# A transformer block with retention, windowed attention, memory cross-attention and gated FFN

A Trainium2 kernel in Tile, and a series of changes to it. Each change is traced through the code, then its result is given.

The kernel runs 1024 sequence tokens and 64 sample tokens through projections, retention, windowed attention, cross-attention and a gated feed-forward part, passing intermediates between phases through DRAM scratch tensors such as `d_qkv`, `d_mix` and `d_op`. `split` turns a float32 operand into a high and a low F32R part, and `mm3` or `multiply` adds three matmuls per product in PSUM. Many large products go through `strassen`, which forms four output quarters from seven products P1 to P7 (without P2 and P4 when `part` is set), or through `plain`, which forms them from eight. ScalarE and VectorE evacuate the results and, with GpSimd, combine them, while `run_later` and the generator `filler` place deferred work between matmuls. Slots are given per tag at a tile's first write, and all semaphores come from tracked reads and writes of the tiles.

## The inputs

The reference program's inputs, by name, type and shape:

~~~text
x_prompt: float32 [1, 1024, 1024]
x_sample: float32 [1, 64, 1024]
cache_ret_state: float32 [1, 1, 4, 256, 256]
cache_swa_k: float32 [1, 1, 128, 2, 64]
cache_swa_v: float32 [1, 1, 128, 2, 64]
cache_mem_k: float32 [1, 1, 256, 4, 256]
cache_mem_v: float32 [1, 1, 256, 4, 256]
mem_prompt: float32 [1, 256, 1024]
rel_bias: float32 [32, 16]
g_attn: float32 [1, 1024]
w_in: float32 [1, 1024, 7424]
w_ret_out: float32 [1, 1024, 1024]
w_swa_out: float32 [1, 1024, 1024]
w_mix_out: float32 [1, 1024, 1024]
swa_sinks: float32 [1, 16]
g_cross: float32 [1, 1024]
g_mem: float32 [1, 1024]
w_cq: float32 [1, 1024, 1024]
w_mk: float32 [1, 1024, 1024]
w_mv: float32 [1, 1024, 1024]
w_co: float32 [1, 1024, 1024]
g_ffn: float32 [1, 1024]
w_gate: float32 [1, 1024, 2816]
w_up: float32 [1, 1024, 2816]
w_down: float32 [1, 2816, 1024]
g_final: float32 [1024]
~~~

## The kernel

This version passes the check below. Parts that the changes do not touch are left out, as marked.

~~~python
import math
from contextlib import ExitStack, contextmanager
import numpy as np
import concourse.bacc as bacc
import concourse.bass as bass
import concourse.tile as tile
from concourse import mybir
from concourse.bass_utils import run_bass_kernel_spmd
F32 = mybir.dt.float32
F32R = mybir.dt.float32r
AF = mybir.ActivationFunctionType
ALU = mybir.AluOpType
AX = mybir.AxisListType
PSUM = bass.MemoryType.PSUM
DRAM = bass.MemoryType.DRAM
P = 128
D = 1024
KT = D // P
SEQ = 1024
SMP = 64
T = SEQ + SMP
CH = ((0, 384), (384, 384), (768, 320))
CQ = ((0, 256), (256, 256), (512, 256), (768, 320))
BLK = 256
NBLK = SEQ // BLK
H = 4
NMEM = 256
DFF = 2816
FT = DFF // P
GROUPS = (8, 8, 6)
EPS = 1e-6
NPAIR = 8
NKEY = 192
KC = SEQ + P + SMP
HALF = T // 2
HC = HALF // 2
OPS = ("B11", "T1", "T2", "B21", "T3", "B22", "T4", "B12")
# ... lines 38 to 79 left out
def build(nc, io, decay):
    ctx = ExitStack()
    with tile.TileContext(nc, schedule_with_timeline_sim=True) as tc, ctx:
        Kernel(nc, tc, io, decay).run()
class Ring:
    def __init__(self, pool):
        self.pool, self.next = pool, 0
    def tile(self, name, dt=F32R, slot=None):
        if slot is None:
            slot, self.next = self.next, (self.next + 1) % KT
        return self.pool.tile([P, 2, T], dt, tag=f"slot{slot}", name=name)
class Kernel:
    def __init__(self, nc, tc, io, decay):
        self.nc, self.tc, self.io, self.decay = nc, tc, io, decay
        self.later = []
        self.refill = None
    def load(self, out, in_):
        return self.nc.sync.dma_start(out, in_).ins
    def store(self, out, in_):
        self.nc.sync.dma_start(out, in_)
    def split(self, src, hi, lo):
        self.last_cast = self.nc.scalar.copy(hi, src).ins
        self.nc.vector.tensor_tensor(out=lo, in0=src, in1=hi.bitcast(F32), op=ALU.subtract)
    def unit(self, src, blocks, width=P, room=None):
        return self.unit_parts(self.unit_raw(src, blocks, width, room), blocks, width)
    def unit_raw(self, src, blocks, width=P, room=None):
        raw = room() if room else self.wp.tile([P, 1024], F32, tag="raw", bufs=2, name="raw")
        self.loaded = self.load(raw[:, :blocks * width].rearrange("p (a b) -> p a b", b=width), src)
        return raw
# ... lines 109 to 116 left out
    def new_op(self):
        return self.wp.tile([P, 2, 512], F32R, tag="wq", bufs=self.wbufs, name="wq")
    def mm3(self, ps, wh, wl, xh, xl, start, stop):
        mm = self.nc.tensor.matmul
        mm(ps, wh, xh, start=start, stop=False)
        mm(ps, wh, xl, start=False, stop=False)
        self.last_mm = mm(ps, wl, xh, start=False, stop=stop).ins
    def dense(self, unit, xs, c0, n):
        ps = self.dense_psum()
        nk = len(xs)
# ... lines 127 to 130 left out
    def run_later(self):
        later, self.later = self.later, []
        for f in later:
            f()
    def weight_ops(self, raws, n=512, skip=()):
# ... lines 136 to 139 left out
        w = {}
        def put(name, src):
            if name in skip:
                return
            q = w[name] = self.new_op()
            self.split(src, q[:, 0, :n], q[:, 1, :n])
        tt = nc.gpsimd.tensor_tensor
        put("P1", a11)
        put("P2", a12)
        tt(out=a11, in0=a11, in1=a21, op=sub)
        tt(out=a21, in0=a21, in1=a22, op=add)
        put("P7", a11)
        tt(out=a11, in0=a22, in1=a11, op=sub)
        put("P6", a11)
        put("P5", a21)
        tt(out=a12, in0=a12, in1=a11, op=sub)
        put("P3", a12)
        put("P4", a22)
        return w
    def bank_pair(self):
        return self.ps.tile([P, 2, 512], F32, tag="q", name="pq")
    def multiply(self, ps, w, xs, first=True, last=True):
        mm = self.nc.tensor.matmul
        for k, x in enumerate(xs):
            ks = slice(k * P, (k + 1) * P)
            start, stop = first and k == 0, last and k == len(xs) - 1
            for c in range(2):
                cs = slice(c * HC, (c + 1) * HC)
                mm(ps[:, c, :HC], w[:, 0, ks], x[:, 0, cs], start=start, stop=False)
                mm(ps[:, c, :HC], w[:, 0, ks], x[:, 1, cs], start=False, stop=False)
            for c in range(2):
                self.last_mm = mm(ps[:, c, :HC], w[:, 1, ks], x[:, 0, c * HC:(c + 1) * HC], start=False, stop=stop).ins
        return ps[:, :, :HC]
    def product(self, w, x, name, operand):
        ps = self.multiply(self.bank_pair(), w[name], x[operand])
        if self.refill is not None:
            self.refill(operand)
        return ps
    def plain_weights(self, raws, n=512):
# ... lines 179 to 183 left out
        return w
    def plain(self, w, x, emit, early=None):
        ps = {}
        def part(i, t, j):
            if j == 0:
                ps[i, t] = self.bank_pair()
            return self.multiply(ps[i, t], w[i, j], x[f"B{j + 1}{t + 1}"], j == 0, j == 1)
        for i, t in ((0, 0), (1, 0), (0, 1)):
            part(i, t, 0)
        if early is not None:
            with self.tc.issue_after(self.last_mm):
                early()
        out = [part(i, 0, 1) for i in range(2)]
        out.append(part(0, 1, 1))
        with self.tc.issue_after(self.last_mm):
            self.run_later()
        for (i, t), o in zip(((0, 0), (1, 0), (0, 1)), out):
            emit(i, t, o, None)
        part(1, 1, 0)
        emit(1, 1, part(1, 1, 1), None)
    def strassen(self, w, x, emit, part=False):
        nc = self.nc
        u1, u2, u3, u5 = (self.fp.tile([P, 2, HC], F32, tag=t, bufs=1, name=t) for t in ("u1", "u2", "u3", "u5"))
        add = lambda out, a, b: nc.vector.tensor_tensor(out=out, in0=a, in1=b, op=ALU.add)
        ps = self.product(w, x, "P1", "B11")
        self.run_later()
        nc.scalar.copy(u1, ps)
        emit(0, 0, None if part else self.product(w, x, "P2", "B21"), u1)
        add(u2, self.product(w, x, "P6", "T2"), u1)
        add(u5, self.product(w, x, "P5", "T1"), u2)
        ps = self.product(w, x, "P7", "T3")
        add(u3, ps, u2)
        emit(1, 1, ps, u5)
        emit(0, 1, self.product(w, x, "P3", "B22"), u5)
        emit(1, 0, None if part else self.product(w, x, "P4", "T4"), u3)
    def gained(self, dst, c0, n, src, g, k):
        nc = self.nc
        hi, lo = dst[:, 0, c0:c0 + n], dst[:, 1, c0:c0 + n]
        nc.scalar.mul(hi, src, g[:, k:k + 1])
        nc.vector.scalar_tensor_tensor(lo, src, g[:, k:k + 1], hi.bitcast(F32), ALU.mult, ALU.subtract)
    def add_square(self, acc, src, first, pool, n):
        nc = self.nc
        if first:
            nc.scalar.activation(acc, src, AF.Square)
        else:
            sq = pool.tile([P, 384], F32, tag="sq", bufs=1, name="sq")
            nc.scalar.activation(sq[:, :n], src, AF.Square)
            nc.vector.tensor_tensor(out=acc, in0=acc, in1=sq[:, :n], op=ALU.add)
    def rsqrt(self, out, ps, count, root=None, times=None):
        with self.tc.high_priority():
            self.rsqrt_steps(out, ps, count, root, times)
    def rsqrt_steps(self, out, ps, count, root, times):
        nc = self.nc
        np_, n = out.shape
        v = self.np.tile([P, 16], F32, tag="v", bufs=2, name="rs_v")[:np_, :n]
        t = self.np.tile([P, 16], F32, tag="t", bufs=2, name="rs_t")[:np_, :n]
# ... lines 240 to 247 left out
        if times is not None:
            nc.vector.tensor_tensor(out=out, in0=out, in1=times, op=ALU.mult)
    def token_rstd(self, r, squares, spans, count, root=None, times=None):
        ps = self.norm_psum("pt")
        pv = ps[:, :2 * len(spans)].rearrange("p (t two) -> p t two", two=2)
# ... lines 253 to 256 left out
    def to_rstd(self, out, squares, root=None, times=None):
        self.spread(out, self.some_rstd(squares, root, times))
    def some_rstd(self, squares, root=None, times=None):
        spans = self.spans(squares.shape[1])
        r = self.np.tile([P, 4], F32, tag="r", bufs=2, name="rs_r")[:, :len(spans)]
        self.token_rstd(r, [squares], spans, D, root, times)
        return r
    def spans(self, n):
        return [(min(a, n - P), P) for a in range(0, n, P)]
# ... lines 266 to 273 left out
    def run(self):
        nc, tc, io = self.nc, self.tc, self.io
        with ExitStack() as ctx:
            cp = ctx.enter_context(tc.tile_pool(name="const", bufs=1, reuse_waits="tile"))
            self.np = ctx.enter_context(tc.tile_pool(name="norm", bufs=1, reuse_waits="tile"))
            dp = ctx.enter_context(tc.tile_pool(name="scratch", bufs=1, reuse_waits="tile", space=DRAM))
            self.ident = cp.tile([P, P], F32, name="ident")
            self.ones = cp.tile([P, P], F32, name="ones")
            self.gains = cp.tile([P, 5, KT], F32, name="gains")
            self.load(self.gains, io["g_all"])
            nc.vector.memset(self.ones, 1.0)
            self.rstd = cp.tile([P, T], F32, name="rstd")
            self.root = cp.tile([P, len(CH), 3], F32, name="root")
            self.rtok = cp.tile([P, 9], F32, name="rtok")
            nc.vector.memset(self.rtok, 1.0)
            self.mtok = cp.tile([P, 2], F32, name="mtok")
            self.tab = cp.tile([P, 2, H, 3], F32, name="tab")
            self.tok = cp.tile([P, 3, H, 9], F32, name="tok")
            self.sinks = cp.tile([P, NPAIR], F32, name="sinks")
            self.d_mk = dp.tile([H, P, 2, NMEM], F32, name="d_mk")
            self.d_mv = dp.tile([H, P, 2, NMEM], F32, name="d_mv")
            self.d_ret = dp.tile([KT, P, T], F32, name="d_ret")
            self.d_swa = dp.tile([KT, P, T], F32, name="d_swa")
            self.d_gate = [dp.tile([KT, P, T], F32, name=f"d_gate{i}") for i in range(3)]
            self.d_mix = dp.tile([KT, P, T], F32, name="d_mix")
            self.d_h = [dp.tile([KT, P, T], F32, name=f"d_h{i}") for i in range(2)]
            self.d_op = dp.tile([len(OPS), FT // 2, P, HALF], F32, name="d_op")
            self.d_rb = dp.tile([16, 64 * 256], F32, name="d_rb")
            self.d_qkv = dp.tile([3, KT, P, T], F32, name="d_qkv")
            self.d_skv = dp.tile([2, P, T], F32, name="d_skv")
            self.d_sq = dp.tile([NPAIR // 2, P, 17, 2, 64], F32, name="d_sq")
            with ExitStack() as sctx:
                self.rings = [Ring(sctx.enter_context(tc.tile_pool(name=f"ring{i}", bufs=1, reuse_waits="tile", side="right")))
# ... lines 307 to 310 left out
                with self.weights(6):
# ... lines 312 to 315 left out
                    rp = sctx.enter_context(tc.tile_pool(name="rf", bufs=1, reuse_waits="tile", side="right"))
                    self.rstd_f = rp.tile([P, T], F32, name="rstd_f")
# ... lines 318 to 322 left out
    def weights(self, bufs):
        self.wbufs = bufs
        with ExitStack() as ctx:
            self.wp = ctx.enter_context(self.tc.tile_pool(name="weights", bufs=2, reuse_waits="tile"))
            yield
    @contextmanager
    def plain_psum(self, **where):
        with ExitStack() as ctx:
            pd = ctx.enter_context(self.tc.tile_pool(name="pd", bufs=3, reuse_waits="tile", space=PSUM, **where))
            self.dense_psum = lambda: pd.tile([P, 512], F32, tag="d", name="pd")
            yield
    def new_b12(self, ctx, **where):
        bp = ctx.enter_context(self.tc.tile_pool(name="b12", bufs=1, reuse_waits="tile", **where))
        self.b12 = bp.tile([P, 4, 2, HALF], F32R, name="b12")
    def start_phase(self, ctx):
        nc, tc, io = self.nc, self.tc, self.io
        g = self.gains[:, 0, :]
        xg = self.ring_tiles(0, KT // 2, "xg", F32)
        self.xg = [xg[k // 2][:, k % 2, :] for k in range(KT)]
        self.ops, self.slots = {}, {}
        self.new_b12(ctx)
        sp = ctx.enter_context(tc.tile_pool(name="sp", bufs=1, reuse_waits="tile"))
        self.early = [sp.tile([P, 2, HC], F32, name=f"early{i}") for i in range(4)]
        xr = lambda: sp.tile([P, HALF], F32, tag="xr", bufs=4, name="xr")
        raws = [self.wp.tile([P, 1024], F32, tag="raw", bufs=2, name="raw") for i in range(2)]
        def columns(j):
            for i in range(2):
                self.load(raws[i][:, j * 512:(j + 1) * 512].rearrange("p (k m) -> p k m", m=P), io["w_v"][i][:, 4 * j:4 * j + 4])
        def pieces(k0, t):
            hs = slice(t * HALF, (t + 1) * HALF)
            for k in range(k0, k0 + 4):
                x = xr()
                self.load(x, io["xT"][k, :, hs])
                nc.scalar.mul(self.xg[k][:, hs], x, g[:, k:k + 1])
        for n, (k0, t) in enumerate(((0, 0), (0, 1), (4, 0), (4, 1))):
            pieces(k0, t)
            if n < 2:
                columns(n)
            if n == 1:
                self.operands_early()
        self.load(self.ident, io["c_ident"])
        w = self.plain_weights(raws)
        self.operands_late(self.first_sums)
        return w
    def token_squares(self):
        nc, tags = self.nc, ("kt", "vb", "ss", "st")
        for t in range(2):
            hs = slice(t * HALF, (t + 1) * HALF)
            for k in range(KT):
                x = self.ra.tile([P, HALF], F32, tag=tags[k % 4], bufs=1, name="xsq")
# ... lines 373 to 394 left out
    def memory_phase(self, mp):
        nc, tc, io = self.nc, self.tc, self.io
        g_mem = self.gains[:, 4, :]
        mr = self.mem.enter_context(tc.tile_pool(name="mr", bufs=1, reuse_waits="tile", side="right"))
        ms = self.ms = [mr.tile([P, 2, NMEM], F32R, name=f"ms{k}") for k in range(KT)]
        macc = mp.tile([P, NMEM], F32, name="macc")
        out = lambda: mp.tile([P, NMEM], F32, tag="mo", bufs=4, name="mo")
        room = lambda: mp.tile([P, 1024], F32, tag="mw", bufs=3, name="mw")
        for k in range(KT):
            x = mp.tile([P, NMEM], F32, tag="mraw", bufs=2, name="mraw")
# ... lines 405 to 435 left out
    def bias_table(self):
        nc, io = self.nc, self.io
        t = self.ra.tile([P, BLK + 16], F32, tag="sf", bufs=1, name="table")
        rb = self.ra.tile([P, 2, BLK], F32, tag="o", bufs=1, name="rb")[:16, 0, :]
# ... lines 440 to 446 left out
        row = self.np.tile([1, 16], F32, tag="row", bufs=1, name="row")
        self.load(row, io["sinks"])
        ps = self.norm_psum("ps")
        nc.tensor.matmul(ps[:, :16], self.ones[:1, :], row, start=True, stop=True)
        for e in range(2):
            rows = slice(e * 64, (e + 1) * 64)
            nc.vector.tensor_copy(self.sinks[rows, :], ps[rows, :16].rearrange("p (a b) -> p a b", b=2)[:, :, e])
    def project_phase(self):
        nc, tc, io = self.nc, self.tc, self.io
        with ExitStack() as ctx:
            self.fp = ctx.enter_context(tc.tile_pool(name="fa", bufs=1, reuse_waits="tile"))
            self.ps = ctx.enter_context(tc.tile_pool(name="psa", bufs=3, reuse_waits="tile", space=PSUM))
            self.pr = ctx.enter_context(tc.tile_pool(name="pr", bufs=2, reuse_waits="tile", space=PSUM))
            self.norm_psum = lambda name: self.pr.tile([P, 512], F32, tag="r", name=name)
            sctx = ctx.enter_context(ExitStack())
            first = self.start_phase(sctx)
            stage = self.early
            count = [0]
            half = lambda t: slice(t * HALF, (t + 1) * HALF)
            flat = lambda o: o.rearrange("p b c -> p (b c)")
            def staged():
                count[0] += 1
                return stage[(count[0] - 1) % len(stage)]
            def taken(ps, sb):
                o = staged()
                if sb is None:
                    nc.scalar.copy(o, ps)
                else:
                    nc.vector.tensor_tensor(out=o, in0=ps, in1=sb, op=ALU.add)
                return flat(o)
            def project(w, put, act=None, other=None):
                def emit(i, t, ps, sb):
                    o = taken(ps, sb)
                    (nc.vector if act is not None else nc.gpsimd).tensor_tensor(
                        out=o, in0=o, in1=self.rstd[:, half(t)], op=ALU.mult)
                    if act is not None:
                        nc.scalar.activation(o, o, act)
                    if other is not None:
                        r = op.tile([P, HALF], F32, tag="other", bufs=4, name="other")
                        self.load(r, other(i)[:, half(t)])
                        nc.gpsimd.tensor_tensor(out=o, in0=o, in1=r, op=ALU.mult)
                    put(i, t, o)
                cast = self.last_cast
                self.strassen(w, self.ops, emit)
                return cast
            def rotated(w, h, j):
                done = {}
                def emit(i, t, ps, sb):
                    done[i, t] = taken(ps, sb)
                    if (1 - i, t) not in done:
                        return
                    a, b = done[0, t], done[1, t]
                    cos, sin = (rope[:, i, half(t)] for i in range(2))
                    sa, sb = flat(staged()), flat(staged())
                    tt = nc.vector.tensor_tensor
                    tt(out=sa, in0=a, in1=sin, op=ALU.mult)
                    tt(out=sb, in0=b, in1=sin, op=ALU.mult)
                    tt(out=a, in0=a, in1=cos, op=ALU.mult)
                    tt(out=b, in0=b, in1=cos, op=ALU.mult)
                    nc.gpsimd.tensor_tensor(out=a, in0=a, in1=sb, op=ALU.subtract)
                    nc.gpsimd.tensor_tensor(out=b, in0=b, in1=sa, op=ALU.add)
                    self.store(self.d_qkv[j, 2 * h, :, half(t)], a)
                    self.store(self.d_qkv[j, 2 * h + 1, :, half(t)], b)
                self.strassen(w, self.ops, emit)
            def values(w, h, by=self.strassen):
                def emit(i, t, ps, sb):
                    self.store(self.d_qkv[2, 2 * h + i, :, half(t)], taken(ps, sb))
                by(w, self.ops, emit)
            pair = lambda w, h: self.load_ops([io[w][2 * h + i] for i in range(2)])
            def queries(p):
                def put(i, t, o):
                    d = self.d_sq[p, :, :, i, :]
                    r = lambda x: x.rearrange("p (c q) -> p c q", q=64)
                    if t == 0:
                        self.store(d[:, 0:8, :], r(o[:, :512]))
                        self.store(d[:, 8, 0:32], o[:, 512:])
                    else:
                        self.store(d[:, 8, 32:64], o[:, :32])
                        self.store(d[:, 9:17, :], r(o[:, 32:]))
# ... lines 526 to 530 left out
            with ExitStack() as rctx:
                self.ra = rctx.enter_context(tc.tile_pool(name="ra", bufs=1, reuse_waits="tile"))
                rope = self.ra.tile([P, 2, T], F32, name="rope")
# ... lines 534 to 552 left out
            op = ctx.enter_context(tc.tile_pool(name="op", bufs=1, reuse_waits="tile"))
            mp = ctx.enter_context(tc.tile_pool(name="mp", bufs=1, reuse_waits="tile"))
# ... lines 555 to 583 left out
    def bank(self, name):
        return self.pr.tile([P, 2, BLK], F32, tag="r", name=name)
# ... lines 586 to 592 left out
    def retention(self, h):
# ... lines 594 to 596 left out
        dm = ra.tile([P, BLK + P + SMP], F32, tag="dm", bufs=1, name="dm")
# ... lines 598 to 600 left out
        new = lambda tag, dt=F32: ra.tile([P, 2, BLK], F32, tag=tag, bufs=1, name=tag)
        pair = lambda tag: ra.tile([P, 2, 2, BLK], F32R, tag=tag, bufs=1, name=tag)
        state = st = None
        for b in range(NBLK):
# ... lines 605 to 632 left out
            sf = ra.tile([P, BLK + P], F32, tag="sf", bufs=1, name="sf")
            ss = ra.tile([P, 2, BLK + P], F32R, tag="ss", bufs=1, name="ss")
# ... lines 635 to 650 left out
            for it in range(2):
# ... lines 652 to 655 left out
                if b > 0:
                    ts = slice(it * P, (it + 1) * P)
                    for dt in range(2):
                        self.mm3(po[:, it, :], qs[:, 0, dt, ts], qs[:, 1, dt, ts], st[:, 0, dt, :], st[:, 1, dt, :],
                                 False, dt == 1)
            if b < NBLK - 1:
                st = pair("st")
# ... lines 663 to 666 left out
        kf, qf = (ra.tile([P, 2, SMP], F32, tag=tag, bufs=1, name=tag) for tag in ("sf", "qsm"))
        self.load(s0, io["cstate"][h].rearrange("(t p) e -> p t e", p=P))
        vf = vf[:, :, :SMP]
        for j, x in ((1, kf), (2, vf), (0, qf)):
            self.load(x, src(j, SEQ, SMP))
        kv = ra.tile([P, 2, BLK], F32, tag="kt", bufs=1, name="kvs")
        pk = self.turned(kf, SMP)
        nc.vector.tensor_scalar(kv[:SMP, 0, :], pk[:SMP, 0, :], self.tok[:SMP, 0, h, 8:], None, ALU.mult)
        pv = self.turned(vf, SMP)
        nc.vector.tensor_scalar(kv[:SMP, 1, :], pv[:SMP, 0, :], self.rtok[:SMP, 8:], None, ALU.mult)
        pss = self.bank("psss")
        for dt in range(2):
            mm(pss[:SMP, 0, :SMP], kf[:, dt, :], qf[:, dt, :], start=dt == 0, stop=dt == 1)
        sf = ra.tile([P, SMP], F32, tag="sfs", bufs=1, name="sfs")
        nc.vector.scalar_tensor_tensor(sf[:SMP], pss[:SMP, 0, :SMP], self.rtok[:SMP, 8:], dm[:SMP, BLK + P:],
                                       ALU.mult, ALU.mult)
        po = self.bank("pos")
        for dt in range(2):
            mm(po[:SMP, 0, :], qf[:, dt, :], s0[:, dt, :], start=dt == 0, stop=False)
        mm(po[:SMP, 0, :], sf[:SMP], kv[:SMP, 1, :], start=False, stop=True)
        pkv = self.bank("pkvs")
        for dt in range(2):
            mm(pkv[:, dt, :], kv[:SMP, 0, dt * P:(dt + 1) * P], kv[:SMP, 1, :], start=True, stop=True)
        nc.vector.scalar_tensor_tensor(s0, s0, g64, pkv, ALU.mult, ALU.add)
        self.store(io["o_rss"][h].rearrange("(t p) e -> p t e", p=P), s0)
        self.ret_out(h, po, 8, SEQ, SMP)
    def ret_out(self, h, po, t0, c0, n):
        nc, ra = self.nc, self.ra
        o = ra.tile([P, 2, BLK], F32, tag="o", bufs=1, name="ret_o")
        nt, w = (n + P - 1) // P, min(n, P)
        small = lambda tag: self.np.tile([P, 2], F32, tag=tag, bufs=2, name=tag)[:w, :nt]
        v, r = small("rv"), small("rr")
        for i in range(nt):
            nc.scalar.activation(o[:w, i, :], po[:w, i, :], AF.Square, accum_out=v[:, i:i + 1])
        nc.scalar.copy(o[:w, :nt], po[:w, :nt])
        ts = slice(t0, t0 + nt)
        nc.vector.tensor_tensor(out=v, in0=v, in1=self.tok[:w, 2, h, ts], op=ALU.mult)
        self.rsqrt(r, v, 1, times=self.tok[:w, 1, h, ts])
        for i in range(nt):
            nc.scalar.mul(o[:w, i, :], o[:w, i, :], r[:, i:i + 1])
        pb = self.bank("pb")
        for i in range(nt):
            for et in range(2):
                nc.tensor.transpose(pb[:, et, i * P:i * P + w], o[:w, i, et * P:(et + 1) * P], self.ident[:w, :w])
        turned = ra.tile([P, 2, BLK], F32, tag="ot", bufs=1, name="ret_t")
        nc.vector.tensor_copy(turned[:, :, :n], pb[:, :, :n])
        self.store(self.d_ret[2 * h:2 * h + 2, :, c0:c0 + n].rearrange("t p c -> p t c"), turned[:, :, :n])
    def load_raws(self, srcs):
        raws = []
        for src in srcs:
            raw = self.wp.tile([P, 1024], F32, tag="raw", bufs=2, name="raw")
# ... lines 718 to 720 left out
    def load_ops(self, srcs):
        return self.weight_ops(self.load_raws(srcs))
    def stage_tiles(self):
        return [t[:, i, j * HALF:(j + 1) * HALF].rearrange("p (b c) -> p b c", b=2)
                for t in self.ring_tiles(0, 2, "stage", F32) for i in range(2) for j in range(2)]
    def mix_phase(self):
        with ExitStack() as ctx:
            filler = []
            def fill():
                pieces = self.filler()
                yield [pieces] * 4
                yield [pieces] * 4
                count, steps, done = 48 - 8, 2 * 17, 0
                for i in range(steps):
                    goal = count * (i + 1) // steps
                    yield [pieces] * (goal - done)
                    done = goal
                yield [pieces] * 8
            self.swa(ctx, fill())
        self.merge_swa()
    def in_order(self, emit):
        with self.tc.issue_after(self.last_mm):
            return emit()
    def pieces(self, unit, xs, c0, n):
        ps = self.dense_psum()
        nk = len(xs)
# ... lines 747 to 752 left out
    def swa(self, ctx, fill):
        nc, tc, io = self.nc, self.tc, self.io
        if True:
            sw = self.sw = ctx.enter_context(tc.tile_pool(name="sw", bufs=5, reuse_waits="tile"))
            pw = ctx.enter_context(tc.tile_pool(name="pw", bufs=1, reuse_waits="tile", space=PSUM))
# ... lines 758 to 800 left out
            def scores(c, hf):
# ... lines 802 to 805 left out
                pss = pw.tile([P, 2, 512], F32, tag="s", name="pss")
# ... lines 807 to 812 left out
                t = sw.tile([P, 2, 2, NKEY], F32, tag="t", name="t")
                ps = pss[:, :, :2 * NKEY].rearrange("p v (i n) -> p v i n", n=NKEY)
                bs = bias.rearrange("p (v h i) n -> p v h i n", v=2, h=2)
                nm = sw.tile([P, 2, 2], F32, tag="nm", name="nm")
# ... lines 817 to 826 left out
                den = sw.tile([P, 2, 2], F32, tag="den", name="den")
                es = sw.tile([P, 2, 2], F32, tag="es", name="es")
# ... lines 829 to 839 left out
            def turn(c, hf):
# ... lines 841 to 845 left out
                for k0 in range(0, nk, P):
                    n = min(P, nk - k0)
                    pp = pw.tile([P, 512], F32, tag=f"pt{len(parts)}", name="pp")
                    for j, (v, i) in enumerate(units):
                        self.last_mm = nc.tensor.transpose(pp[:n, j * P:(j + 1) * P], t[:, v, i, k0:k0 + n], self.ident).ins
                    pT = sw.tile([P, 512], F32, tag=f"pT{len(parts)}", bufs=2, name="pT")
# ... lines 852 to 857 left out
            def weigh(c, hf):
                parts = live.pop((c, hf))
                if hf == 0:
                    outs["po"] = pw.tile([P, 512], F32, tag="out", name="pout")
# ... lines 862 to 868 left out
                if c % 2 == 0:
                    outs["osb"] = sw.tile([P, KT, 2, 64], F32, tag="osb", bufs=2, name="osb")
# ... lines 871 to 896 left out
    def load_queries(self, qTs, c):
        nq = min(4, 17 - c)
        src = self.d_sq[:, :, c:c + nq].rearrange("i p c a q -> p i (c a q)")
        self.load(qTs[c // 4 % 2][:, :, :nq, :].rearrange("p i c e -> p i (c e)"), src)
    def ring_tiles(self, i, n, what, dt=F32R):
        return [self.rings[i].tile(f"{what}{k}", dt) for k in range(n)]
# ... lines 903 to 911 left out
    def filler(self):
        nc, tc, io = self.nc, self.tc, self.io
        if True:
            def ld():
                self.lds.append(self.lds.pop(0))
                return self.lds[-1]
            rets = self.ring_tiles(1, KT, "ret")
            def operands(c0, n):
                after = self.loaded
                for k in range(KT):
                    a = ld()
                    with tc.issue_after(after):
                        ins = self.load(a[:, :n], self.d_gate[0][k, :, c0:c0 + n])
                    if c0 == 0:
                        self.operand_loaded = ins
                    self.split(a[:, :n], rets[k][:, 0, c0:c0 + n], rets[k][:, 1, c0:c0 + n])
            raws = [self.unit_raw(io["w_mv"][3, i], 4, 256) for i in range(2)]
            operands(*CH[0])
            for h in range(2, H):
                us = self.first_units if h == 2 else [self.unit_parts(raw, 4, 256) for raw in raws]
                operands(*CH[h - 1])
                for t in range(2):
                    ps = self.dense_psum()
                    for k in range(KT):
                        x = self.ms[k][:, :, t * P:(t + 1) * P]
                        self.mm3(ps[:, :256], x[:, 0], x[:, 1], *us[k // 4][k % 4], k == 0, k == KT - 1)
                        if k == 3:
                            yield
                    o = ld()[:, :256]
                    nc.scalar.mul(o, ps[:, :256], self.mtok[:, t:t + 1])
                    self.store(self.d_mv[h, :, t, :], o)
                    self.store(io["o_mv"][t * P:(t + 1) * P, h * 256:(h + 1) * 256], o)
                    yield
            for m in range(KT):
                u = self.unit(io["w_ret_out"][m], KT)
                for c0, n in CH:
                    g = ld()
                    self.load(g[:, :n], self.d_gate[1][m, :, c0:c0 + n])
                    for ps in self.pieces(u, rets, c0, n):
                        if ps is None:
                            yield
                    nc.vector.tensor_tensor(out=g[:, :n], in0=ps, in1=g[:, :n], op=ALU.mult)
                    self.store(self.d_mix[m, :, c0:c0 + n], g[:, :n])
                    yield
    def merge_swa(self):
        nc, tc, io = self.nc, self.tc, self.io
        with ExitStack() as ctx:
            bp = ctx.enter_context(tc.tile_pool(name="bq", bufs=2, reuse_waits="tile"))
            pn = ctx.enter_context(tc.tile_pool(name="pnb", bufs=1, reuse_waits="tile", space=PSUM))
            self.norm_psum = lambda name: pn.tile([P, 512], F32, tag="n", name=name)
            ld = lambda: bp.tile([P, 384], F32, tag="ld", bufs=8, name="ld")
# ... lines 963 to 992 left out
    def cross_phase(self):
        nc, tc, io = self.nc, self.tc, self.io
        mm = nc.tensor.matmul
        with ExitStack() as ctx:
            cp = ctx.enter_context(tc.tile_pool(name="cp", bufs=1, reuse_waits="tile"))
            pc = ctx.enter_context(tc.tile_pool(name="pc", bufs=1, reuse_waits="tile", space=PSUM))
            self.norm_psum = lambda name: pc.tile([P, 512], F32, tag="t", name=name)
            t2 = lambda name: cp.tile([P, 2, 256], F32, tag="t2", bufs=4, name=name)
            outs = [None] * H
            def small_softmax(ps, rows, units, p):
                nm = cp.tile([P, 2], F32, tag="nm", bufs=2, name="cnm")
                den = cp.tile([P, 2], F32, tag="den", bufs=2, name="cden")
# ... lines 1005 to 1012 left out
            def attend(h):
                us = [self.unit(io["w_cq"][2 * h + i], KT) for i in range(2)]
                hl = []
                for src in (self.d_mk, self.d_mv):
                    raw = t2("mraw")
                    self.load(raw, src[h])
                    s = cp.tile([P, 2, 2, 256], F32R, tag=f"m{len(hl)}", bufs=1, name="mkv")
# ... lines 1020 to 1023 left out
                for c0, n in CQ:
# ... lines 1025 to 1028 left out
                    qs = cp.tile([P, 2, 2, 256], F32R, tag="qs", bufs=2, name="cqs")
                    self.split(qf, qs[:, 0], qs[:, 1])
                    if n > 256:
                        qsm = cp.tile([P, 2, SMP], F32, tag="qsm", bufs=1, name="qsm")
                        for i in range(2):
                            nc.vector.tensor_tensor(out=qsm[:, i, :], in0=ps[i][:, 256:n], in1=self.rstd[:, SEQ:T], op=ALU.mult)
                    pss = pc.tile([P, 2, 256], F32, tag="s", bufs=2, name="css")
# ... lines 1036 to 1041 left out
                    pt = pc.tile([P, 2, 256], F32, tag="t", bufs=1, name="cpt")
# ... lines 1043 to 1045 left out
                    pT = cp.tile([P, 2, 2, 256], F32R, tag="pT", bufs=1, name="cpT")
                    self.split(pt, pT[:, 0], pT[:, 1])
                    po = pc.tile([P, 2, 256], F32, tag="o", bufs=2, name="cpo")
# ... lines 1049 to 1059 left out
                pss = pc.tile([P, 2, 256], F32, tag="s", bufs=2, name="csss")
# ... lines 1061 to 1064 left out
                pt = pc.tile([P, 2, 256], F32, tag="t", bufs=1, name="cpts")
                for kt in range(2):
                    nc.tensor.transpose(pt[:, kt, :SMP], p[:SMP, 0, kt * P:(kt + 1) * P], self.ident[:SMP, :SMP])
                pT = cp.tile([P, 2, SMP], F32, tag="pTs", bufs=1, name="cpTs")
                nc.vector.tensor_copy(pT, pt[:, :, :SMP])
                po = pc.tile([P, 2, 256], F32, tag="o", bufs=2, name="cpos")
# ... lines 1071 to 1079 left out
    def cross_out_phase(self):
        nc, tc, io = self.nc, self.tc, self.io
        with ExitStack() as ctx:
            cq = ctx.enter_context(tc.tile_pool(name="cq", bufs=1, reuse_waits="tile"))
            ctx.enter_context(self.plain_psum(side="right"))
            pn = ctx.enter_context(tc.tile_pool(name="pnc", bufs=1, reuse_waits="tile", space=PSUM, side="right"))
            self.norm_psum = lambda name: pn.tile([P, 512], F32, tag="n", name=name)
# ... lines 1087 to 1091 left out
            for m, u, (c0, n) in self.m_major(units, CH, tail=2):
# ... lines 1093 to 1095 left out
                x = cq.tile([P, 384], F32, tag="hx", bufs=4, name="hx")[:, :n]
# ... lines 1097 to 1104 left out
                if m == KT - 1:
                    root = self.root[:, c0 // 384, :]
                    def first(acc=acc, root=root):
                        rs.append(self.some_rstd(acc, times=root))
                    norms.append((first, lambda acc=acc, i=len(norms): self.spread(acc, rs[i])))
# ... lines 1110 to 1120 left out
    def new_operand(self, name):
        ring, slots = self.slots[name]
        ts = [self.rings[ring].tile(name, slot=i) for i in slots]
        self.ops[name] = [t.rearrange("p a (b c) -> p (a b) c", b=2)[:, 2 * i:2 * i + 2, :] for t in ts for i in range(2)]
    def quarters(self, k):
        lo, hi = self.xg[k], self.xg[k + 4]
        return lo[:, :HALF], lo[:, HALF:], hi[:, :HALF], hi[:, HALF:]
    def put_op(self, name, k, src):
        o = self.ops[name][k]
        self.split(src, o[:, 0], o[:, 1])
    def put_sum(self, name, k, out, a, b):
        self.nc.vector.tensor_tensor(out=out, in0=a, in1=b, op=ALU.subtract)
        self.put_op(name, k, out)
# ... lines 1134 to 1141 left out
    def first_sums(self):
        for k in range(4):
            b11, b12, _, _ = self.quarters(k)
            self.put_sum("T1", k, b12, b12, b11)
    def operands_late(self, sums=None):
# ... lines 1147 to 1154 left out
        for k, (b11, b12, b21, b22) in enumerate(qs):
            self.put_sum("T2", k, b12, b22, b12)
        for k, (b11, b12, b21, b22) in enumerate(qs):
            self.put_sum("T3", k, b11, b12, b11)
        self.op_tiles(0, ("T4",))
        for k, (b11, b12, b21, b22) in enumerate(qs):
            self.put_sum("T4", k, b21, b21, b12)
    def ffn_phase(self):
        nc, tc, io = self.nc, self.tc, self.io
        with ExitStack() as ctx:
            self.hl = ctx.enter_context(tc.tile_pool(name="hl", bufs=4, reuse_waits="tile"))
            self.ps = ctx.enter_context(tc.tile_pool(name="pst", bufs=4, reuse_waits="tile", space=PSUM))
            self.norm_psum = lambda name: self.ps.tile([P, 2, 512], F32, tag="q", name=name)[:, 0, :]
            starts = [sum(GROUPS[:i]) for i in range(len(GROUPS))]
            self.fp = ctx.enter_context(tc.tile_pool(name="fu", bufs=1, reuse_waits="tile"))
            with ExitStack() as gctx:
                self.hp = gctx.enter_context(tc.tile_pool(name="fg", bufs=4, reuse_waits="tile"))
                self.gate_up([(f0 + j, f0 + g // 2 + j) for f0, g in zip(starts, GROUPS) for j in range(g // 2)])
            self.yp = ctx.enter_context(tc.tile_pool(name="fd", bufs=1, reuse_waits="tile"))
            self.down(starts)
    def gate_up(self, pairs):
        nc, io = self.nc, self.io
        pair = lambda w, fs: self.load_ops([io[w][f] for f in fs])
        first = self.plain_weights(self.load_raws([io["w_gate"][f] for f in pairs[0]]))
        self.operands_late()
        stage = self.stage_tiles()
        r = [self.rstd_f[:, t * HALF:(t + 1) * HALF].rearrange("p (b c) -> p b c", b=2) for t in range(2)]
        later_gates = {(i, t): stage[2 * i + t] for i in range(2) for t in range(2)}
        gates = {it: self.hl.tile([P, HALF], F32, tag="hl", name="g0").rearrange("p (b c) -> p b c", b=2) for it in later_gates}
        flat = lambda h: h.rearrange("p b c -> p (b c)")
        self.ahead = {}
        for n, fs in enumerate(pairs):
# ... lines 1187 to 1190 left out
            def save(name, src, n=n):
                self.store(self.d_op[OPS.index(name), n], src)
            def gate(i, t, ps, sb):
                g = gates[i, t]
                if sb is not None:
                    nc.vector.tensor_tensor(out=g, in0=ps, in1=sb, op=ALU.add)
                nc.vector.tensor_tensor(out=g, in0=ps if sb is None else g, in1=r[t], op=ALU.mult)
                nc.scalar.activation(g, g, AF.Silu)
                nc.gpsimd.tensor_tensor(out=g, in0=g, in1=r[t], op=ALU.mult)
            def up(i, t, ps, sb, h=h, save=save, n=n):
                o = stage[4 + 2 * i + t]
                nc.vector.tensor_tensor(out=o, in0=ps, in1=sb, op=ALU.add)
                nc.vector.tensor_tensor(out=o, in0=o, in1=gates[i, t], op=ALU.mult)
                h[i, t] = o = flat(o)
                new = lambda: self.hp.tile([P, HALF], F32, tag="ht", name="ht")
                tt = (nc.gpsimd if n < len(pairs) - 1 else nc.vector).tensor_tensor
                if (i, t) == (0, 1):
                    save("B12", o)
                else:
                    save({(0, 0): "B11", (1, 1): "B22", (1, 0): "B21"}[i, t], o)
                if (i, t) == (0, 1):
                    t1, t2, t3 = new(), new(), new()
                    tt(out=t1, in0=o, in1=h[0, 0], op=ALU.subtract)
                    save("T1", t1)
                    tt(out=t2, in0=h[1, 1], in1=t1, op=ALU.subtract)
                    save("T2", t2)
                    tt(out=t3, in0=h[1, 1], in1=o, op=ALU.subtract)
                    save("T3", t3)
                    h["T2"] = t2
                if (i, t) == (1, 0):
                    t4 = new()
                    tt(out=t4, in0=o, in1=h["T2"], op=ALU.subtract)
                    save("T4", t4)
# ... lines 1224 to 1228 left out
            if n == 1:
                self.temp.close()
                more = self.temp.enter_context(self.tc.tile_pool(name="hl2", bufs=6, reuse_waits="tile", side="right"))
# ... lines 1232 to 1243 left out
    def turn_last(self, name):
        if name not in ("B21", "T4"):
            self.load_operand(name, len(GROUPS) - 1)
# ... lines 1247 to 1251 left out
    def fetch(self, name, group):
        n0 = sum(GROUPS[:group]) // 2
        for k in range(GROUPS[group] // 2):
            self.pools = self.pools[1:] + self.pools[:1]
            a = self.pools[0].tile([P, HALF], F32, tag="hl", name="hl")
            self.load(a, self.d_op[OPS.index(name), n0 + k])
            yield a
    def down(self, starts):
# ... lines 1260 to 1263 left out
        y += [self.yp.tile([P, T], F32, name=f"y{i}") for i in range(3)]
        half = lambda m, t: y[m][:, t * HALF:(t + 1) * HALF]
        def add(m, i, t, ps, sb):
            v = half(m + i, t).rearrange("p (b c) -> p b c", b=2)
            if ps is not None:
                nc.vector.tensor_tensor(out=v, in0=ps, in1=v, op=ALU.add)
            if sb is not None:
                nc.gpsimd.tensor_tensor(out=v, in0=sb, in1=v, op=ALU.add)
        begun = set()
        def complete(m, c0, n):
# ... lines 1274 to 1277 left out
            else:
                sq = self.hl.tile([P, HALF], F32, tag="hl", name="sq")[:, :n]
# ... lines 1280 to 1282 left out
        def load_half(tile, m, a, b):
            self.load(tile.rearrange("p (k m) -> p k m", m=P), io["w_down"][m, :, a:b, :])
        for gi, g in enumerate(GROUPS):
            last = gi == len(GROUPS) - 1
            f0, n = starts[gi], g * P // 2
            for m in range(0, KT, 2):
                def emit(i, t, ps, sb, m=m):
                    add(m, i, t, ps, sb)
                    if last and t == 1:
                        complete(m + i, HALF, HALF)
                raws = [self.wp.tile([P, 1024], F32, tag="raw", bufs=2, name="raw") for i in range(2)]
# ... lines 1294 to 1317 left out
        for m in range(0, KT, 2):
            raw = self.wp.tile([P, 1024], F32, tag="raw", bufs=2, name="raw")
            for i in range(2):
                load_half(raw[:, i * n:(i + 1) * n], m + i, f0 + g // 2, f0 + g)
            ring, slots = self.slots["B11" if m < 4 else "T1"]
            q = self.rings[ring].tile("wb", slot=slots[m // 2 % 2])
            self.split(raw[:, :2 * n], q[:, 0, :2 * n], q[:, 1, :2 * n])
            rest += [(m + i, q[:, :, i * n:(i + 1) * n], self.ops[("B21", "T4")[i]]) for i in range(2)]
        for c0 in (0, HC):
            for m, q, xs in rest:
                ps = self.ps.tile([P, 2, 512], F32, tag="q", name="pq")[:, 0, :HC]
                for k, x in enumerate(xs):
                    ks = slice(k * P, (k + 1) * P)
                    x = x.rearrange("p a (b c) -> p a b c", b=2)[:, :, c0 // HC]
                    self.mm3(ps, q[:, 0, ks], q[:, 1, ks], x[:, 0], x[:, 1], k == 0, k == len(xs) - 1)
                v = y[m][:, c0:c0 + HC]
                nc.vector.tensor_tensor(out=v, in0=ps, in1=v, op=ALU.add)
                complete(m, c0, HC)
            if c0 == 0:
                self.final_norm(HALF, HALF)
# ... lines 1338 to 1341 left out
    def final_norm(self, c0, n):
# ... lines 1343 to 1345 left out
        with self.tc.high_priority():
            r = self.np.tile([P, 5], F32, tag="rf", bufs=2, name="rs_f")[:, :len(spans)]
# ... lines 1348 to 1360 left out
def tiles(w):
    k, m = w.shape
    return np.ascontiguousarray(w.reshape(k // P, P, m // P, P).transpose(2, 1, 0, 3))
def halves(w):
    k, m = w.shape
    return np.ascontiguousarray(w.reshape(2, 4, P, m // 256, 256).transpose(3, 0, 2, 1, 4))
def kernel(**inputs):
# ... lines 1368 to 1401 left out
    io = {k: nc.dram_tensor(k, v.shape, mybir.dt.from_np(v.dtype), kind="ExternalInput").ap() for k, v in arr.items()}
# ... lines 1403 to 1406 left out
    for k, s in outs.items():
        io[k] = nc.dram_tensor(k, s, F32, kind="ExternalOutput").ap()
# ... lines 1409 to 1423 left out
~~~

## The check

Each version is built for the chip and then run in the instruction-level simulator with its race detector on. The run must end, and the outputs must be finite and agree with the reference within bounds. A version can fail by a data race (a PSUM bank conflict among them), a semaphore race, a deadlock, NaN or inf, wrong values, a read of memory that it has not written, or a refusal by the build. The simulator fills memory that was never written with NaN and refuses most reads of bytes that still belong to an earlier tile. Tile gives a tile its slot at its first write; tiles of one tag take their slots in the order in which the code first writes them, while other ready work may be reordered; a deadlock over slots is found when the kernel is built.

## Change 1, to the kernel above

~~~diff
--- before.py
+++ after.py
@@ -664,7 +664,8 @@
             self.ret_out(h, po, 2 * b, c0, BLK)
         self.store(io["o_rsp"][h].rearrange("(t p) e -> p t e", p=P), state)
         s0, vf = new("state"), new("vf")
-        kf, qf = (ra.tile([P, 2, SMP], F32, tag=tag, bufs=1, name=tag) for tag in ("sf", "qsm"))
+        small = ra.tile([P, 5, SMP], F32, tag="sf", bufs=1, name="small")
+        kf, qf, sf = small[:, :2], small[:, 2:4], small[:, 4]
         self.load(s0, io["cstate"][h].rearrange("(t p) e -> p t e", p=P))
         vf = vf[:, :, :SMP]
         for j, x in ((1, kf), (2, vf), (0, qf)):
@@ -677,7 +678,6 @@
         pss = self.bank("psss")
         for dt in range(2):
             mm(pss[:SMP, 0, :SMP], kf[:, dt, :], qf[:, dt, :], start=dt == 0, stop=dt == 1)
-        sf = ra.tile([P, SMP], F32, tag="sfs", bufs=1, name="sfs")
         nc.vector.scalar_tensor_tensor(sf[:SMP], pss[:SMP, 0, :SMP], self.rtok[:SMP, 8:], dm[:SMP, BLK + P:],
                                        ALU.mult, ALU.mult)
         po = self.bank("pos")
@@ -729,7 +729,7 @@
             def fill():
                 pieces = self.filler()
                 yield [pieces] * 4
-                yield [pieces] * 4
+                yield []
                 count, steps, done = 48 - 8, 2 * 17, 0
                 for i in range(steps):
                     goal = count * (i + 1) // steps
~~~

This change places `kf`, `qf` and `sf` of the sample step in one tile of tag `"sf"`, and replaces the second `yield [pieces] * 4` of `fill` with `yield []`. Two things are to be checked: whether `filler` is still advanced to its end, so that all of `d_mix` is stored before `merge_swa` reads it, and whether the three views of `small` stay disjoint and within the slot.

Each entry of a list that `fill` yields stands for one advance of the generator `filler`. There, `for h in range(2, H)` makes two passes over two values of `t` with two yields each, which is 8. The loop over `m` and `CH` has 24 passes, and `fill` budgets 48 advances for it: per pass, one inside `pieces` and one after the store to `d_mix`. The total is 56. The old lists gave 4 + 4 + 40 + 8 = 56 advances; with `yield []` they give 4 + 0 + 40 + 8 = 52.

Eight of the 52 go to the first loop, and 44 cover 22 passes. The last stored pass is `m` = 7, `c0` = 0. The passes of `m` = 7 at columns 384 and 768 never reach their stores.

The views of `small` are rows 0–1, 2–3 and 4 of five rows of 64 floats. They are disjoint, and 320 floats fit the `"sf"` slot sized by `[P, BLK + P]`, 384 floats. That place holds, but `merge_swa` reads a 128 by 384 block of `d_mix` that still carries the NaN fill.

Verdict: it produces NaN or inf.

Result: the version produced NaN or inf.

~~~text
NonfiniteError: d_mix_83 has 49152 nan elements, 100%
~~~

## Change 2, to the kernel above

~~~diff
--- before.py
+++ after.py
@@ -1,5 +1,6 @@
 import math
 from contextlib import ExitStack, contextmanager
+from functools import partial
 import numpy as np
 import concourse.bacc as bacc
 import concourse.bass as bass
@@ -150,16 +151,21 @@
         tt(out=a21, in0=a21, in1=a22, op=add)
         put("P7", a11)
         tt(out=a11, in0=a22, in1=a11, op=sub)
-        put("P6", a11)
-        put("P5", a21)
+        for name in ("P5", "P6") if skip else ("P6", "P5"):
+            put(name, a21 if name == "P5" else a11)
         tt(out=a12, in0=a12, in1=a11, op=sub)
         put("P3", a12)
         put("P4", a22)
         return w
-    def bank_pair(self):
-        return self.ps.tile([P, 2, 512], F32, tag="q", name="pq")
-    def multiply(self, ps, w, xs, first=True, last=True):
-        mm = self.nc.tensor.matmul
+    def bank_pair(self, at=None):
+        if at is None:
+            at, self.next_pair = self.next_pair, (self.next_pair + 1) % self.pairs
+        return self.ps.tile([P, 2, 512], F32, tag=f"q{at % self.pairs}", bufs=1, name="pq")
+    def bank_pairs(self, ctx, n):
+        self.pairs, self.next_pair = n, 0
+        self.ps = ctx.enter_context(self.tc.tile_pool(name="ps", bufs=1, reuse_waits="tile", space=PSUM))
+    def multiply(self, ps, w, xs, first=True, last=True, read=False):
+        mm = partial(self.nc.tensor.matmul, skip_group_check=read)
         for k, x in enumerate(xs):
             ks = slice(k * P, (k + 1) * P)
             start, stop = first and k == 0, last and k == len(xs) - 1
@@ -170,8 +176,8 @@
             for c in range(2):
                 self.last_mm = mm(ps[:, c, :HC], w[:, 1, ks], x[:, 0, c * HC:(c + 1) * HC], start=False, stop=stop).ins
         return ps[:, :, :HC]
-    def product(self, w, x, name, operand):
-        ps = self.multiply(self.bank_pair(), w[name], x[operand])
+    def product(self, w, x, name, operand, ps, first=True, last=True):
+        ps = self.multiply(ps, w[name], x[operand], first, last, not (first and last))
         if self.refill is not None:
             self.refill(operand)
         return ps
@@ -204,18 +210,32 @@
     def strassen(self, w, x, emit, part=False):
         nc = self.nc
         u1, u2, u3, u5 = (self.fp.tile([P, 2, HC], F32, tag=t, bufs=1, name=t) for t in ("u1", "u2", "u3", "u5"))
-        add = lambda out, a, b: nc.vector.tensor_tensor(out=out, in0=a, in1=b, op=ALU.add)
-        ps = self.product(w, x, "P1", "B11")
+        a = self.next_pair
+        self.next_pair = (a + 1) % self.pairs
+        acc, e = self.bank_pair(a), None
+        more = a + (1 if self.pairs == 3 or part else 3)
+        ps = self.product(w, x, "P1", "B11", acc, last=False)
         self.run_later()
-        nc.scalar.copy(u1, ps)
-        emit(0, 0, None if part else self.product(w, x, "P2", "B21"), u1)
-        add(u2, self.product(w, x, "P6", "T2"), u1)
-        add(u5, self.product(w, x, "P5", "T1"), u2)
-        ps = self.product(w, x, "P7", "T3")
-        add(u3, ps, u2)
-        emit(1, 1, ps, u5)
-        emit(0, 1, self.product(w, x, "P3", "B22"), u5)
-        emit(1, 0, None if part else self.product(w, x, "P4", "T4"), u3)
+        if part:
+            emit(0, 0, ps, None)
+            e = self.product(w, x, "P5", "T1", self.bank_pair(a + 2))
+        else:
+            nc.scalar.copy(u1, ps)
+            emit(0, 0, self.product(w, x, "P2", "B21", self.bank_pair(a + 1)), u1)
+        nc.scalar.copy(u2, self.product(w, x, "P6", "T2", acc, False, False))
+        if not part:
+            e = self.product(w, x, "P5", "T1", self.bank_pair(a + 2))
+        nc.vector.tensor_tensor(out=u5, in0=e, in1=u2, op=ALU.add)
+        if part:
+            emit(0, 1, self.product(w, x, "P3", "B22", self.bank_pair(more)), u5)
+        ps = self.product(w, x, "P7", "T3", acc, False, part)
+        nc.scalar.copy(u3, ps)
+        emit(1, 1, e, u3)
+        if part:
+            emit(1, 0, ps, None)
+        else:
+            emit(0, 1, self.product(w, x, "P3", "B22", self.bank_pair(more)), u5)
+            emit(1, 0, self.product(w, x, "P4", "T4", acc, False, True), None)
     def gained(self, dst, c0, n, src, g, k):
         nc = self.nc
         hi, lo = dst[:, 0, c0:c0 + n], dst[:, 1, c0:c0 + n]
@@ -455,7 +475,7 @@
         nc, tc, io = self.nc, self.tc, self.io
         with ExitStack() as ctx:
             self.fp = ctx.enter_context(tc.tile_pool(name="fa", bufs=1, reuse_waits="tile"))
-            self.ps = ctx.enter_context(tc.tile_pool(name="psa", bufs=3, reuse_waits="tile", space=PSUM))
+            self.bank_pairs(ctx, 3)
             self.pr = ctx.enter_context(tc.tile_pool(name="pr", bufs=2, reuse_waits="tile", space=PSUM))
             self.norm_psum = lambda name: self.pr.tile([P, 512], F32, tag="r", name=name)
             sctx = ctx.enter_context(ExitStack())
@@ -1163,8 +1183,8 @@
         nc, tc, io = self.nc, self.tc, self.io
         with ExitStack() as ctx:
             self.hl = ctx.enter_context(tc.tile_pool(name="hl", bufs=4, reuse_waits="tile"))
-            self.ps = ctx.enter_context(tc.tile_pool(name="pst", bufs=4, reuse_waits="tile", space=PSUM))
-            self.norm_psum = lambda name: self.ps.tile([P, 2, 512], F32, tag="q", name=name)[:, 0, :]
+            self.bank_pairs(ctx, 4)
+            self.norm_psum = lambda name: self.bank_pair(self.next_pair)[:, 0, :]
             starts = [sum(GROUPS[:i]) for i in range(len(GROUPS))]
             self.fp = ctx.enter_context(tc.tile_pool(name="fu", bufs=1, reuse_waits="tile"))
             with ExitStack() as gctx:
@@ -1199,8 +1219,9 @@
                 nc.gpsimd.tensor_tensor(out=g, in0=g, in1=r[t], op=ALU.mult)
             def up(i, t, ps, sb, h=h, save=save, n=n):
                 o = stage[4 + 2 * i + t]
-                nc.vector.tensor_tensor(out=o, in0=ps, in1=sb, op=ALU.add)
-                nc.vector.tensor_tensor(out=o, in0=o, in1=gates[i, t], op=ALU.mult)
+                if sb is not None:
+                    nc.vector.tensor_tensor(out=o, in0=ps, in1=sb, op=ALU.add)
+                nc.vector.tensor_tensor(out=o, in0=ps if sb is None else o, in1=gates[i, t], op=ALU.mult)
                 h[i, t] = o = flat(o)
                 new = lambda: self.hp.tile([P, HALF], F32, tag="ht", name="ht")
                 tt = (nc.gpsimd if n < len(pairs) - 1 else nc.vector).tensor_tensor
@@ -1325,7 +1346,7 @@
             rest += [(m + i, q[:, :, i * n:(i + 1) * n], self.ops[("B21", "T4")[i]]) for i in range(2)]
         for c0 in (0, HC):
             for m, q, xs in rest:
-                ps = self.ps.tile([P, 2, 512], F32, tag="q", name="pq")[:, 0, :HC]
+                ps = self.bank_pair()[:, 0, :HC]
                 for k, x in enumerate(xs):
                     ks = slice(k * P, (k + 1) * P)
                     x = x.rearrange("p a (b c) -> p a b c", b=2)[:, :, c0 // HC]
~~~

This change accumulates several products of `strassen` in one PSUM pair, `acc`, read between products, and gives each bank pair its own tag. Two things are to be checked: whether every read of `acc` sees exactly the products summed so far and later matmuls add to them, and whether no tile of a `q` tag waits on an earlier tile whose release depends on it.

`acc` spans two banks, one per `c`, with 272 columns used in each. Of the products into `acc`, only `P1` has `first` as True, so only its first matmul into each bank carries `start`; `P6`, `P7` and `P4` carry none. The PSUM page of the Trainium skill says that such a matmul adds where the written bit is set, that only TensorE changes the bits, and that a synchronised read inside a group is allowed. Tracked dependencies order each read between the products around it. Thus `u1` is P1, `u2` is P1+P6, `u3` is P1+P6+P7, and `emit(1, 0)` sees P4 added to that. With `part`, `acc` is read after P1, P6 and P7.

With three pairs, `P2` takes `a + 1`, `P5` takes `a + 2`, `P3` takes `a + 1` again, and the next call starts at `a + 1`. Every wait is on an `emit` written earlier. With four pairs, `P3` takes `a + 3`, or `a + 1` when `part` leaves out `P2`. `plain` opens three pairs; `bank_pair(self.next_pair)` does not advance, so every norm tile there uses the fourth. No wait points forward.

Verdict: it passes the check.

Result: the version passed the check.

## Change 3, on top of change 2

~~~diff
--- before.py
+++ after.py
@@ -496,9 +496,15 @@
                 return flat(o)
             def project(w, put, act=None, other=None):
                 def emit(i, t, ps, sb):
-                    o = taken(ps, sb)
-                    (nc.vector if act is not None else nc.gpsimd).tensor_tensor(
-                        out=o, in0=o, in1=self.rstd[:, half(t)], op=ALU.mult)
+                    if sb is None:
+                        o = staged()
+                        nc.vector.tensor_tensor(out=o, in0=ps, op=ALU.mult,
+                                                in1=self.rstd[:, half(t)].rearrange("p (b c) -> p b c", b=2))
+                        o = flat(o)
+                    else:
+                        o = taken(ps, sb)
+                        (nc.vector if act is not None else nc.gpsimd).tensor_tensor(
+                            out=o, in0=o, in1=self.rstd[:, half(t)], op=ALU.mult)
                     if act is not None:
                         nc.scalar.activation(o, o, act)
                     if other is not None:
~~~

This change makes the `emit` of `project` multiply `ps` by `self.rstd` straight from PSUM into a staged tile when `sb` is None. Two things are to be checked: whether `self.rstd` becomes available without needing the bank pair that this multiply now holds, and whether the rearranged `self.rstd` half matches `ps` and the `staged()` tile element for element, so that `put` receives the same columns.

In `project_phase`, `norm_psum` takes tiles of tag `"r"` from `self.pr`, a pool with two buffers, while the products use `q0`, `q1` and `q2` of pool `ps`. There `self.rstd` is filled by `token_squares` and then `spread_roots`, and the PSUM tiles of `token_roots` and `spread_roots` come from `self.norm_psum`. `strassen` also calls `self.run_later()` after `P1`, but `self.later` is empty in this phase; `spread_roots` is called at `h == 0`, ahead of the first `project` call, so the filling of `self.rstd` is written ahead of the new multiply. The multiply keeps `acc` until `self.rstd` is ready, and the norm tiles for it come from the other pool, so the wait closes no circle over the `q` tags.

`sb` is None only at `emit(1, 0, ...)`. `ps` is `[P, 2, 272]`, the staged tile is `[P, 2, HC]` with `HC` 272, and `half(t)` has 544 columns, so `"p (b c) -> p b c"` with `b=2` gives the same shape. `multiply` puts columns `c * HC` onward into `ps[:, c, :HC]`, so element (b, c) is column 272b + c in all three, and `flat(o)` restores that order for `put`. One input is in PSUM and one in SBUF, within VectorE's limit of one PSUM tensor input on the PSUM page of the Trainium skill.

Verdict: it passes the check.

Result: the version passed the check.

## Change 4, on top of change 3

~~~diff
--- before.py
+++ after.py
@@ -235,7 +235,7 @@
             emit(1, 0, ps, None)
         else:
             emit(0, 1, self.product(w, x, "P3", "B22", self.bank_pair(more)), u5)
-            emit(1, 0, self.product(w, x, "P4", "T4", acc, False, True), None)
+            emit(1, 0, self.product(w, x, "P4", "T4", acc, False), None)
     def gained(self, dst, c0, n, src, g, k):
         nc = self.nc
         hi, lo = dst[:, 0, c0:c0 + n], dst[:, 1, c0:c0 + n]
@@ -1190,7 +1190,7 @@
         with ExitStack() as ctx:
             self.hl = ctx.enter_context(tc.tile_pool(name="hl", bufs=4, reuse_waits="tile"))
             self.bank_pairs(ctx, 4)
-            self.norm_psum = lambda name: self.bank_pair(self.next_pair)[:, 0, :]
+            self.norm_psum = lambda name: self.bank_pair()[:, 0, :]
             starts = [sum(GROUPS[:i]) for i in range(len(GROUPS))]
             self.fp = ctx.enter_context(tc.tile_pool(name="fu", bufs=1, reuse_waits="tile"))
             with ExitStack() as gctx:
~~~

This change drops the explicit last argument from the `P4` product and makes the `norm_psum` of `ffn_phase` advance `next_pair` at each call. Two things are to be checked: whether no norm tile lands on a bank pair held open by `plain` or `strassen` whose release needs that norm's result, and whether the `P4` product closes `acc` with the same `stop` flag as before.

`bank_pairs(ctx, 4)` gives four tags of one slot each. For the first gate pass `plain` opens pairs (0, 0), (1, 0) and (0, 1) on `q0`, `q1` and `q2`, leaving `next_pair` at 3, and calls `run_later()` before any `emit`. `gate` reads a pair with `in1=r[t]`, a half of `self.rstd_f`, so a pair is released only once that half is filled. The halves are columns 0–543 and 544–1087. The chunks of `CH` start at 0, 384 and 768, with one `spread` each in `norms`, so each half needs two spreads.

With the advancing lambda the norm tile of `self.last_roots`, which `plain` calls as `early`, takes `q3`, the two spreads left in `self.later`, at columns 384 and 768, take `q0` and `q1`, and `part(1, 1, 0)` takes `q2`. The first spread, already run in `cross_out_phase`, fills one chunk, which completes neither half. The second waits for pair (0, 0) and the third for pair (1, 0), both needing half 0. `part(1, 1, 0)` waits for pair (0, 1), which needs half 1. No reader can run, and the weight slots behind them stay held.

At `P4`, `last` defaults to True, so `first`, `last` and `stop` are unchanged. The circle over `q0`, `q1` and `q2` remains.

Verdict: it deadlocks.

Result: the version deadlocked.

~~~text
DeadlockException: Deadlock detected!
Tile pq_16951 (needed by I-16952, InstMatmult from kernel.py::292) is waiting for a slot of tag 'q0' of pool 'ps' (bufs=1); all of that tag's slots are held by pq_16790.
Tile pq_16956 (needed by I-16957, InstMatmult from kernel.py::292) is waiting for a slot of tag 'q1' of pool 'ps' (bufs=1); all of that tag's slots are held by pq_16815.
Tile pq_16970 (needed by I-16971, InstMatmult from kernel.py::174) is waiting for a slot of tag 'q2' of pool 'ps' (bufs=1); all of that tag's slots are held by pq_16840.
Tile raw_17482 (needed by I-17483, InstDMACopy from kernel.py::98) is waiting for a slot of tag 'raw' (without tag= or offset=, a tile's tag is its name) of pool 'weights' (bufs=2); all of that tag's slots are held by raw_17254, raw_17256.
[cut]
~~~

## Change 5, on top of change 3

~~~diff
--- before.py
+++ after.py
@@ -1,6 +1,5 @@
 import math
 from contextlib import ExitStack, contextmanager
-from functools import partial
 import numpy as np
 import concourse.bacc as bacc
 import concourse.bass as bass
@@ -164,8 +163,8 @@
     def bank_pairs(self, ctx, n):
         self.pairs, self.next_pair = n, 0
         self.ps = ctx.enter_context(self.tc.tile_pool(name="ps", bufs=1, reuse_waits="tile", space=PSUM))
-    def multiply(self, ps, w, xs, first=True, last=True, read=False):
-        mm = partial(self.nc.tensor.matmul, skip_group_check=read)
+    def multiply(self, ps, w, xs, first=True, last=True):
+        mm = self.nc.tensor.matmul
         for k, x in enumerate(xs):
             ks = slice(k * P, (k + 1) * P)
             start, stop = first and k == 0, last and k == len(xs) - 1
@@ -176,8 +175,8 @@
             for c in range(2):
                 self.last_mm = mm(ps[:, c, :HC], w[:, 1, ks], x[:, 0, c * HC:(c + 1) * HC], start=False, stop=stop).ins
         return ps[:, :, :HC]
-    def product(self, w, x, name, operand, ps, first=True, last=True):
-        ps = self.multiply(ps, w[name], x[operand], first, last, not (first and last))
+    def product(self, w, x, name, operand, ps, first=True):
+        ps = self.multiply(ps, w[name], x[operand], first)
         if self.refill is not None:
             self.refill(operand)
         return ps
@@ -214,7 +213,7 @@
         self.next_pair = (a + 1) % self.pairs
         acc, e = self.bank_pair(a), None
         more = a + (1 if self.pairs == 3 or part else 3)
-        ps = self.product(w, x, "P1", "B11", acc, last=False)
+        ps = self.product(w, x, "P1", "B11", acc)
         self.run_later()
         if part:
             emit(0, 0, ps, None)
@@ -222,20 +221,20 @@
         else:
             nc.scalar.copy(u1, ps)
             emit(0, 0, self.product(w, x, "P2", "B21", self.bank_pair(a + 1)), u1)
-        nc.scalar.copy(u2, self.product(w, x, "P6", "T2", acc, False, False))
+        nc.scalar.copy(u2, self.product(w, x, "P6", "T2", acc, False))
         if not part:
             e = self.product(w, x, "P5", "T1", self.bank_pair(a + 2))
         nc.vector.tensor_tensor(out=u5, in0=e, in1=u2, op=ALU.add)
         if part:
             emit(0, 1, self.product(w, x, "P3", "B22", self.bank_pair(more)), u5)
-        ps = self.product(w, x, "P7", "T3", acc, False, part)
+        ps = self.product(w, x, "P7", "T3", acc, False)
         nc.scalar.copy(u3, ps)
         emit(1, 1, e, u3)
         if part:
             emit(1, 0, ps, None)
         else:
             emit(0, 1, self.product(w, x, "P3", "B22", self.bank_pair(more)), u5)
-            emit(1, 0, self.product(w, x, "P4", "T4", acc, False, True), None)
+            emit(1, 0, self.product(w, x, "P4", "T4", acc, False), None)
     def gained(self, dst, c0, n, src, g, k):
         nc = self.nc
         hi, lo = dst[:, 0, c0:c0 + n], dst[:, 1, c0:c0 + n]
@@ -1190,7 +1189,7 @@
         with ExitStack() as ctx:
             self.hl = ctx.enter_context(tc.tile_pool(name="hl", bufs=4, reuse_waits="tile"))
             self.bank_pairs(ctx, 4)
-            self.norm_psum = lambda name: self.bank_pair(self.next_pair)[:, 0, :]
+            self.norm_psum = lambda name: self.bank_pair()[:, 0, :]
             starts = [sum(GROUPS[:i]) for i in range(len(GROUPS))]
             self.fp = ctx.enter_context(tc.tile_pool(name="fu", bufs=1, reuse_waits="tile"))
             with ExitStack() as gctx:
~~~

This change removes `skip_group_check` and the `last` argument of `product`, so each product into `acc` ends with `stop`, and makes the `norm_psum` of `ffn_phase` advance `next_pair`. Two things are to be checked: whether no norm tile lands on an open bank pair whose release needs that norm's result, and whether matmuls with `start=False` after a `stop` are accepted and still add to `acc`.

The lambda `self.bank_pair()[:, 0, :]` moves `next_pair` on at every norm tile, over four tags of one slot each. When the first gate pass of `plain` reaches `run_later()`, pairs (0, 0), (1, 0) and (0, 1) hold `q0`, `q1` and `q2`. Their reader `gate` multiplies by `r[t]`, so each pair waits for 544 columns of `self.rstd_f`. `norms` has one `spread` per chunk of `CH`, at columns 0, 384 and 768; both halves cross a chunk edge and need two spreads.

The norm tile of `self.last_roots` gets `q3`; the first spread has already run in `cross_out_phase` and finishes one chunk, leaving both halves incomplete. The second needs `q0`, whose release needs half 0. The third needs `q1`, again behind half 0. The next pair, from `part(1, 1, 0)`, needs `q2`, which is behind half 1. Each holder waits for a spread that waits for a holder.

In `product` every call now ends with `stop`, and `P6`, `P7` and `P4` still pass `first` as False. The PSUM page of the Trainium skill says `last_mm` has no effect and the bits stay set, so on the chip these would add to `acc`. The slot circle is met while building, before any matmul runs.

Verdict: it deadlocks.

Result: the version deadlocked.

~~~text
DeadlockException: Deadlock detected!
Tile pq_16951 (needed by I-16952, InstMatmult from kernel.py::291) is waiting for a slot of tag 'q0' of pool 'ps' (bufs=1); all of that tag's slots are held by pq_16790.
Tile pq_16956 (needed by I-16957, InstMatmult from kernel.py::291) is waiting for a slot of tag 'q1' of pool 'ps' (bufs=1); all of that tag's slots are held by pq_16815.
Tile pq_16970 (needed by I-16971, InstMatmult from kernel.py::173) is waiting for a slot of tag 'q2' of pool 'ps' (bufs=1); all of that tag's slots are held by pq_16840.
Tile raw_17482 (needed by I-17483, InstDMACopy from kernel.py::97) is waiting for a slot of tag 'raw' (without tag= or offset=, a tile's tag is its name) of pool 'weights' (bufs=2); all of that tag's slots are held by raw_17254, raw_17256.
[cut]
~~~
